# Reworked routing start, expert residual accumulation and split output projection in a pooled-mixer, MLA and hierarchical-MoE kernel

A Trainium2 kernel in Tile, reviewed for correctness before it was run.

## The reference

~~~python
import math
import jax, jax.numpy as jnp
from jax import lax
import numpy as np
D_MODEL = 1024
BATCH = 1
SEQ = 256
DEPTH = 2
CHUNK = 64
N_A = DEPTH // 2
N_B = DEPTH - N_A
EPS = 1e-6
POOL_WINDOWS = (2, 4, 8, 16)
N_POOL = len(POOL_WINDOWS)
POOL_GD = D_MODEL // N_POOL
N_HEADS = 8
QK_NOPE = 128
QK_ROPE = 64
V_DIM = 128
Q_RANK = 384
KV_RANK = 256
ROPE_THETA = 10000.0
ATTN_SCALE = 1.0 / math.sqrt(QK_NOPE + QK_ROPE)
Q_BLOCK = 128
N_GROUPS = 4
EXPERTS_PER_GROUP = 8
N_EXPERTS = N_GROUPS * EXPERTS_PER_GROUP
TOP_K = 2
D_EXPERT = 512
ROW_BLOCK = 256
kernel_name = "yoco_pool_mla_hier_moe"
def rms_norm(x, g):
    xf = x.astype(jnp.float32)
    y = xf * lax.rsqrt(jnp.mean(xf * xf, axis=-1, keepdims=True) + EPS)
    return (y * g.astype(jnp.float32)).astype(x.dtype)
def rope_tables(seq, dtype):
    half = QK_ROPE // 2
    inv = ROPE_THETA ** (-jnp.arange(half, dtype=jnp.float32) / half)
    ang = jnp.arange(seq, dtype=jnp.float32)[:, None] * inv[None, :]
    return jnp.cos(ang).astype(dtype), jnp.sin(ang).astype(dtype)
def apply_rope(x, cos, sin):
    half = QK_ROPE // 2
    x1, x2 = x[..., :half], x[..., half:]
    return jnp.concatenate([x1 * cos - x2 * sin, x2 * cos + x1 * sin], axis=-1)
def pool_mixer(h, w, b, scale):
    B, S, D = h.shape
    hg = h.reshape(B, S, N_POOL, POOL_GD).astype(jnp.float32)
    csum = jnp.pad(jnp.cumsum(hg, axis=1), ((0, 0), (1, 0), (0, 0), (0, 0)))
    t = jnp.arange(S)
    means = []
    for g, win in enumerate(POOL_WINDOWS):
        lo = jnp.maximum(t + 1 - win, 0)
        cnt = (t + 1 - lo).astype(jnp.float32)
        means.append((csum[:, 1:, g] - csum[:, lo, g]) / cnt[:, None])
    pooled = (jnp.stack(means, axis=2) - hg).astype(h.dtype)
    y = jnp.einsum('bsgc,gcd->bsgd', pooled, w) + b
    return y.reshape(B, S, D) * scale
def shared_kv(x, kv_in_norm, w_dkv, kv_norm, w_uk, w_uv, cos, sin):
    B, S, _ = x.shape
    hs = rms_norm(x, kv_in_norm)
    ckv = hs @ w_dkv
    c_kv = rms_norm(ckv[..., :KV_RANK], kv_norm)
    k_rope = apply_rope(ckv[..., KV_RANK:], cos, sin)
    k_nope = (c_kv @ w_uk).reshape(B, S, N_HEADS, QK_NOPE)
    v = (c_kv @ w_uv).reshape(B, S, N_HEADS, V_DIM)
    return k_nope, k_rope, v
def mla_attention(h, k_nope, k_rope, v, wq_down, q_norm, wq_up, wo, cos, sin):
    B, S, _ = h.shape
    cq = rms_norm(h @ wq_down, q_norm)
    q = (cq @ wq_up).reshape(B, S, N_HEADS, QK_NOPE + QK_ROPE)
    q_nope = q[..., :QK_NOPE]
    q_rope = apply_rope(q[..., QK_NOPE:], cos[:, None, :], sin[:, None, :])
    nb = S // Q_BLOCK
    qn_b = q_nope.reshape(B, nb, Q_BLOCK, N_HEADS, QK_NOPE).transpose(1, 0, 2, 3, 4)
    qr_b = q_rope.reshape(B, nb, Q_BLOCK, N_HEADS, QK_ROPE).transpose(1, 0, 2, 3, 4)
    k_chunk = jnp.arange(S) // CHUNK
    def attend(args):
        qn, qr, i = args
        s = (jnp.einsum('bqhd,bkhd->bhqk', qn, k_nope)
             + jnp.einsum('bqhr,bkr->bhqk', qr, k_rope)).astype(jnp.float32) * ATTN_SCALE
        q_chunk = (i * Q_BLOCK + jnp.arange(Q_BLOCK)) // CHUNK
        mask = k_chunk[None, :] <= q_chunk[:, None]
        s = jnp.where(mask[None, None], s, -jnp.inf)
        p = jax.nn.softmax(s, axis=-1).astype(v.dtype)
        return jnp.einsum('bhqk,bkhd->bqhd', p, v)
    o = lax.map(attend, (qn_b, qr_b, jnp.arange(nb)))
    o = o.transpose(1, 0, 2, 3, 4).reshape(B, S, N_HEADS * V_DIM)
    return o @ wo
def hier_moe(h, rg_w, rg_b, re_w, re_b, w_gate, w_up, w_down):
    B, S, D = h.shape
    T = B * S
    ht = h.reshape(T, D)
    gp = jax.nn.softmax((ht @ rg_w + rg_b).astype(jnp.float32), axis=-1)
    g_idx = jnp.argmax(gp, axis=-1)
    g_prob = jnp.take_along_axis(gp, g_idx[:, None], axis=-1)[:, 0]
    el = (ht @ re_w + re_b).astype(jnp.float32).reshape(T, N_GROUPS, EXPERTS_PER_GROUP)
    el = jnp.take_along_axis(el, g_idx[:, None, None], axis=1)[:, 0]
    top_p, top_i = lax.top_k(jax.nn.softmax(el, axis=-1), TOP_K)
    gates = g_prob[:, None] * top_p / jnp.sum(top_p, axis=-1, keepdims=True)
    expert_ids = (g_idx[:, None] * EXPERTS_PER_GROUP + top_i).astype(jnp.int32)
    N = T * TOP_K
    flat_e = expert_ids.reshape(N)
    flat_tok = jnp.arange(N, dtype=jnp.int32) // TOP_K
    flat_g = gates.reshape(N)
    order = jnp.argsort(flat_e, stable=True)
    sorted_e = flat_e[order]
    counts = jnp.bincount(flat_e, length=N_EXPERTS).astype(jnp.int32)
    padded = ((counts + ROW_BLOCK - 1) // ROW_BLOCK) * ROW_BLOCK
    pad_end = jnp.cumsum(padded)
    pad_start = pad_end - padded
    start = jnp.cumsum(counts) - counts
    dest = pad_start[sorted_e] + (jnp.arange(N, dtype=jnp.int32) - start[sorted_e])
    n_blocks = N // ROW_BLOCK + N_EXPERTS
    n_rows = n_blocks * ROW_BLOCK
    row_tok = jnp.zeros((n_rows,), jnp.int32).at[dest].set(flat_tok[order])
    row_w = jnp.zeros((n_rows,), jnp.float32).at[dest].set(flat_g[order])
    block_e = jnp.clip(jnp.searchsorted(pad_end, jnp.arange(n_blocks) * ROW_BLOCK, side='right'),
                       0, N_EXPERTS - 1).astype(jnp.int32)
    xb = ht[row_tok].reshape(n_blocks, ROW_BLOCK, D)
    def expert_block(args):
        xr, e = args
        return (jax.nn.silu(xr @ w_gate[e]) * (xr @ w_up[e])) @ w_down[e]
    y = lax.map(expert_block, (xb, block_e)).reshape(n_rows, D).astype(jnp.float32)
    out = jnp.zeros((T, D), jnp.float32).at[row_tok].add(y * row_w[:, None])
    return out.astype(h.dtype).reshape(B, S, D)
def setup_inputs(seed: int = 0) -> dict:
    key = jax.random.key(seed)
    ks = iter(jax.random.split(key, 32))
    f32 = jnp.float32
    def nrm(shape, fan_in):
        return jax.random.normal(next(ks), shape, f32) * (fan_in ** -0.5)
    def gain(shape):
        return 1.0 + 0.02 * jax.random.normal(next(ks), shape, f32)
    def small(shape, s=0.01):
        return s * jax.random.normal(next(ks), shape, f32)
    return {
        "x": jax.random.normal(next(ks), (BATCH, SEQ, D_MODEL), f32),
        "pool_norm": gain((N_A, D_MODEL)),
        "pool_w": nrm((N_A, N_POOL, POOL_GD, POOL_GD), POOL_GD),
        "pool_b": small((N_A, N_POOL, POOL_GD)),
        "pool_scale": gain((N_A, D_MODEL)),
        "kv_in_norm": gain((D_MODEL,)),
        "w_dkv": nrm((D_MODEL, KV_RANK + QK_ROPE), D_MODEL),
        "kv_norm": gain((KV_RANK,)),
        "w_uk": nrm((KV_RANK, N_HEADS * QK_NOPE), KV_RANK),
        "w_uv": nrm((KV_RANK, N_HEADS * V_DIM), KV_RANK),
        "attn_norm": gain((N_B, D_MODEL)),
        "wq_down": nrm((N_B, D_MODEL, Q_RANK), D_MODEL),
        "q_norm": gain((N_B, Q_RANK)),
        "wq_up": nrm((N_B, Q_RANK, N_HEADS * (QK_NOPE + QK_ROPE)), Q_RANK),
        "wo": nrm((N_B, N_HEADS * V_DIM, D_MODEL), N_HEADS * V_DIM),
        "ffn_norm": gain((DEPTH, D_MODEL)),
        "router_group_w": nrm((DEPTH, D_MODEL, N_GROUPS), D_MODEL),
        "router_group_b": small((DEPTH, N_GROUPS)),
        "router_expert_w": nrm((DEPTH, D_MODEL, N_EXPERTS), D_MODEL),
        "router_expert_b": small((DEPTH, N_EXPERTS)),
        "w_gate": nrm((DEPTH, N_EXPERTS, D_MODEL, D_EXPERT), D_MODEL),
        "w_up": nrm((DEPTH, N_EXPERTS, D_MODEL, D_EXPERT), D_MODEL),
        "w_down": nrm((DEPTH, N_EXPERTS, D_EXPERT, D_MODEL), D_EXPERT),
        "final_norm": gain((D_MODEL,)),
    }
def reference(x, pool_norm, pool_w, pool_b, pool_scale, kv_in_norm, w_dkv, kv_norm, w_uk, w_uv,
              attn_norm, wq_down, q_norm, wq_up, wo, ffn_norm, router_group_w, router_group_b,
              router_expert_w, router_expert_b, w_gate, w_up, w_down, final_norm):
    S = x.shape[1]
    cos, sin = rope_tables(S, x.dtype)
    k_nope = k_rope = v = None
    for l in range(DEPTH):
        if l < N_A:
            x = x + pool_mixer(rms_norm(x, pool_norm[l]), pool_w[l], pool_b[l], pool_scale[l])
        else:
            if l == N_A:
                k_nope, k_rope, v = shared_kv(x, kv_in_norm, w_dkv, kv_norm, w_uk, w_uv, cos, sin)
            j = l - N_A
            x = x + mla_attention(rms_norm(x, attn_norm[j]), k_nope, k_rope, v,
                                  wq_down[j], q_norm[j], wq_up[j], wo[j], cos, sin)
        x = x + hier_moe(rms_norm(x, ffn_norm[l]), router_group_w[l], router_group_b[l],
                         router_expert_w[l], router_expert_b[l], w_gate[l], w_up[l], w_down[l])
    return rms_norm(x, final_norm)
_drawn_inputs = setup_inputs
def setup_inputs(seed=0):
    import zlib
    import numpy as np
    out = dict(_drawn_inputs(seed))
    spreads = {}
    factors = {'pool_b': 3.36,
     'kv_in_norm': 6.262,
     'kv_norm': 8.0,
     'attn_norm': 5.256,
     'q_norm': 8.0,
     'router_group_b': 8.0,
     'router_expert_b': 3.828,
     'final_norm': 2.904}
    for name, (base, spread) in spreads.items():
        noise = np.random.default_rng([zlib.crc32(name.encode()), seed]).standard_normal(out[name].shape)
        drawn = base * np.exp(spread * noise) if base else spread * noise
        out[name] = __import__('jax').numpy.asarray(drawn.astype(out[name].dtype))
    for name, factor in factors.items():
        out[name] = (out[name] * factor).astype(out[name].dtype)
    return out
~~~

## The kernel before

This version passed the check below.

Parts that the change does not touch are left out, as marked.

~~~python
import math
from contextlib import ExitStack
import numpy as np
import concourse.bass as bass
import concourse.tile as tile
from concourse import mybir
from concourse.bass import ds
from concourse._compat import with_exitstack
F32 = mybir.dt.float32
BF16 = mybir.dt.bfloat16
F32R = mybir.dt.float32r
I32 = mybir.dt.int32
AF = mybir.ActivationFunctionType
OP = mybir.AluOpType
AX = mybir.AxisListType.X
P = 128
S = 256
D = 1024
DC = D // P
NH = 8
SCALE = 1.0 / math.sqrt(192.0)
EPS = 1e-6
WINDOWS = (2, 4, 8, 16)
NE = 32
CAP = 64
NPAIR = NE // 2
NQUAD = NE // 4
NB = 4
SLOTS = 22
NEG = -1e30
BIG = 1000.0
HIT = 1e30
WARM = (4, 5)
CHECK = 4
POOL_CHUNK = 0
MOE_CHUNK = (1, 1 + NPAIR * 12)
ATT_CHUNK = 1 + 2 * NPAIR * 12
END_CHUNK = ATT_CHUNK + 11
NCHUNK = END_CHUNK + 2 * 4
C_POOLG, C_KVG, C_QG, C_CKVG, C_CQG, C_FFN, C_PB, C_PS, C_FN, C_COS, C_SIN, C_RW = \
    0, 8, 16, 24, 26, 29, 45, 53, 61, 69, 133, 197
C_END = C_RW + 2 * 288 + 4
@with_exitstack
def trunk(ctx: ExitStack, tc: tile.TileContext, x_d, w_d, small_d, rows_d, out_d):
    nc = tc.nc
    V, A, G, T = nc.vector, nc.scalar, nc.gpsimd, nc.tensor
    cst = ctx.enter_context(tc.tile_pool(name="cst", bufs=1))
    wk = ctx.enter_context(tc.tile_pool(name="wk", bufs=1))
    pp = ctx.enter_context(tc.tile_pool(name="pp", bufs=1, space=bass.MemoryType.PSUM))
    ctx.enter_context(tc.manual_schedule())
    PS_BUFS = {"g": 1, "u": 1, "t": 2, "c": 4}
    SB_BUFS = {"b4": 2, "b2": 4, "b1": 2}
    def ps(tag):
        return pp.tile([P, 512], F32, name="ps_" + tag, tag=tag, bufs=PS_BUFS[tag])
    def sb(shape, name, tag=None, bufs=1, dt=F32):
        return wk.tile(shape, dt, name=name, tag=tag or name, bufs=SB_BUFS.get(tag, bufs))
    def tokens(name, dt=F32):
        return cst.tile([P, 512], dt, name=name, tag="x", bufs=5)
    xs = [[tokens("x") for _ in range(2)] for _ in range(2)]
    def x(i, a, n):
        return xs[i][a // 512][:, a % 512:a % 512 + n]
    for i in range(2):
        for hh in range(2):
            nc.sync.dma_start(xs[i][hh], x_d[i * P:(i + 1) * P, hh * 512:(hh + 1) * 512])
    xh = cst.tile([P, 2, D], F32R, name="xh")
    small = cst.tile([P, C_END], F32, name="small")
    nc.scalar.dma_start(small, small_d)
    rb = cst.tile([P, 2, 40], F32, name="rb")
    nc.scalar.dma_start(rb.rearrange("p l n -> p (l n)"),
                        bass.AP(tensor=rows_d.tensor, offset=rows_d.offset, ap=[[0, P], [1, 80]]))
    def pairs(l, qs, ks):
        return [MOE_CHUNK[l] + 12 * q + k for q in qs for k in ks]
    def layer(l, amid=()):
        ends = (NPAIR - 2, NPAIR - 1)
        return pairs(l, range(NPAIR - 2), range(12)) + pairs(l, ends[:1], range(8)) + list(amid) + \
            pairs(l, ends[1:], range(8)) + pairs(l, ends[:1], range(8, 12)) + [END_CHUNK + 4 * l + c for c in range(NB)]
    order = [POOL_CHUNK] + layer(0, [ATT_CHUNK])
# ... lines 78 to 81 left out
    def slot(dt=F32):
        return cst.tile([P, 2048], dt, name="slot", tag="slot", bufs=SLOTS)
# ... lines 84 to 88 left out
    def chunk(c):
        return where[c]
    def done(c, keep=False):
        del where[c]
        if keep:
            spare.append(c)
        else:
            load()
    def take(dt=F32):
        spare.pop()
        return slot(dt)
    def drop(n=1):
        spare.extend([None] * n)
# ... lines 102 to 105 left out
    load(SLOTS - 3)
    dif = sb([P, P], "dif", "b1")
    G.iota(dif, pattern=[[1, P]], base=0, channel_multiplier=-1, allow_small_or_imprecise_dtypes=True)
    td = sb([P, 384], "td", "b2")
    G.iota(td[:, 0:256], pattern=[[1, 256]], base=0, channel_multiplier=-1, allow_small_or_imprecise_dtypes=True)
    G.iota(td[:, 256:384], pattern=[[1, 128]], base=0, channel_multiplier=-1, allow_small_or_imprecise_dtypes=True)
    cnt = sb([P, 16], "cnt")
    G.iota(cnt, pattern=[[1, 16]], base=1, channel_multiplier=0, allow_small_or_imprecise_dtypes=True)
    slot_no = cst.tile([P, CAP], F32, name="slot_no")
    G.iota(slot_no, pattern=[[1, CAP]], base=int(BIG), channel_multiplier=0, allow_small_or_imprecise_dtypes=True)
    half = cst.tile([P, 2], F32, name="half")
    G.memset(half, -0.5)
    ident = cst.tile([P, P], F32, name="ident")
    V.tensor_scalar(ident, dif, 0.0, None, op0=OP.is_equal)
    tri = cst.tile([P, P], BF16, name="tri")
    V.tensor_scalar(tri, dif, 0.0, None, op0=OP.is_gt)
    ones_bf = cst.tile([P, P], BF16, name="ones_bf")
    V.memset(ones_bf, 1.0)
    match = cst.tile([P, 2, 8], F32, name="match")
    V.memset(match, 2 * HIT)
    def rsqrt(dst, src, scale):
        G.tensor_scalar(dst, src, scale, EPS, op0=OP.mult, op1=OP.add)
        G.tensor_tensor(dst, dst, half[:, 0:dst.shape[-1]], op=OP.pow)
    class Parts:
        def __init__(self, hi, lo):
            self.hi, self.lo = hi, lo
        def of(self, f):
            return Parts(f(self.hi), f(self.lo))
        def split(self, src):
            V.tensor_copy(self.hi, src)
            V.tensor_tensor(self.lo, src, self.hi.bitcast(F32), op=OP.subtract)
        def split_by(self, src, gains):
            n = range(gains.shape[-1])
            for f in n:
                A.mul(self.hi[:, f], src[:, f], gains[:, f:f + 1])
            for f in n:
                V.scalar_tensor_tensor(self.lo[:, f], src[:, f], gains[:, f:f + 1], self.hi[:, f].bitcast(F32),
                                       op0=OP.mult, op1=OP.subtract)
    def product(o, a, b, start=True, stop=True):
        T.matmul(o, a.hi, b.hi, start=start, stop=False)
        T.matmul(o, a.hi, b.lo, start=False, stop=False)
        T.matmul(o, a.lo, b.hi, start=False, stop=stop)
    band = band_slot[:, 0:1536].rearrange("p (w t) -> p w t", w=4)
    rc = sb([P, 4, 16], "rc", "b1")
    ahead = sb([P, 384], "ahead", "b2")
    V.tensor_scalar(ahead, td, 0.0, BIG, op0=OP.is_lt, op1=OP.mult)
    V.tensor_add(ahead, ahead, td)
    for w, win in enumerate(WINDOWS):
        V.tensor_scalar(rc[:, w], cnt, float(win), 1.0 / win, op0=OP.min, op1=OP.mult)
        V.tensor_scalar(band[:, w], ahead, float(win), 1.0 / win, op0=OP.is_lt, op1=OP.mult)
    V.reciprocal(rc, rc)
    V.tensor_mul(band[:, :, 0:16], band[:, :, 0:16], rc)
    for o in (0, 256):
        V.tensor_sub(band[:, :, o:o + P], band[:, :, o:o + P], ident[:, None, :].to_broadcast([P, 4, P]))
    acc = sb([P, 2, 2], "acc")
    rstd = sb([P, 2], "rstd_p")
    for i, (o, n) in enumerate(((0, 256), (256, 128))):
        for hh in range(2):
            junk = sb([P, 512], "junk", "b4")
            A.activation(junk, xs[i][hh], AF.Square, accum_out=acc[:, hh, i:i + 1])
        V.tensor_add(acc[:, 0, i:i + 1], acc[:, 0, i:i + 1], acc[:, 1, i:i + 1])
        rsqrt(rstd[:, i:i + 1], acc[:, 0, i:i + 1], 1.0 / D)
        V.tensor_scalar(band[:, :, o:o + n], band[:, :, o:o + n], rstd[:, i:i + 1], None, op0=OP.mult)
    def evac(k, dst, src):
        if k % 2:
# ... lines 171 to 173 left out
    def by_row(col, dst):
        for hh in range(2):
            p = ps("t")
            for k in range(4):
                c = col + 4 * hh + k
                T.transpose(p[:, k * P:(k + 1) * P], small[:, c:c + 1].to_broadcast([P, P]), ident)
            A.copy(dst[:, hh * 512:(hh + 1) * 512], p)
        return dst
    bias_b, scale_b = by_row(C_PB, rows_slot[:, 0:D]), by_row(C_PS, rows_slot[:, D:])
    G.tensor_tensor(bias_b, bias_b, scale_b, op=OP.mult)
    pooled = pooled_slot.rearrange("p (c t) -> p c t", c=DC)
    for w in range(4):
        p = ps("c")
        for j in range(2):
            c = 2 * w + j
            T.matmul(p[:, j * 256:(j + 1) * 256], x(0, c * P, P), band[:, w, 0:256],
                     start=True, stop=False, skip_group_check=True)
            T.matmul(p[:, j * 256 + P:(j + 1) * 256], x(1, c * P, P), band[:, w, 256:384],
                     start=False, stop=True, skip_group_check=True)
        for j in range(2):
            c = 2 * w + j
            g = small[:, C_POOLG + c:C_POOLG + c + 1]
            if j:
                A.mul(pooled[:, c], p[:, j * 256:(j + 1) * 256], g)
            else:
                V.tensor_scalar(pooled[:, c], p[:, j * 256:(j + 1) * 256], g, None, op0=OP.mult)
    for l in range(2):
        w = small[:, C_RW + 288 * l:C_RW + 288 * (l + 1)].rearrange("p (k n) -> p k n", n=36)
        g = small[:, C_FFN + 8 * l:C_FFN + 8 * l + 8]
        G.tensor_tensor(w, w, g[:, :, None].to_broadcast([P, DC, 36]), op=OP.mult)
    G.memset(small[:, C_RW + 576:C_END], 0.0)
    pw = chunk(POOL_CHUNK)
    for i in range(2):
        for hh in range(2):
            G.tensor_tensor(xs[i][hh], xs[i][hh], bias_b[:, hh * 512:(hh + 1) * 512], op=OP.add)
    for i in range(2):
        for hh in range(2):
# ... lines 211 to 217 left out
            V.tensor_mul(tt, p, scale_b[:, hh * 512:(hh + 1) * 512])
            xx = xs[i][hh]
            V.tensor_add(xx, xx, tt)
    load(3)
    done(POOL_CHUNK)
    class Route:
        pass
    def route_start(l):
        r = Route()
        r.l = l
        r.ss, r.xT = [None] * 2, [None] * 2
        r.rstd = sb([P, 2], f"rstd{l}")
        r.lg = sb([P, 2, 40], "lg")
        r.g8 = sb([P, 2, 8], "g8")
        r.e8 = sb([P, 2, 8], "e8")
        r.el = sb([P, 2, NE], "el")
        r.mb = sb([P, 2, NE], "mb", dt=BF16)
        r.gw = sb([P, 2, NE], "gw")
        r.pos = sb([P, 2, NE], "pos")
        r.acc = [[ps("c") for _ in range(2)] for _ in range(2)]
        return r
    def warm(n):
        p = ps("u")
        for _ in range(n):
            T.matmul(p, tri, tri[:, 0:1].to_broadcast([P, 512]), start=True, stop=True)
    def route_half(r, i, hh):
        if hh == 0:
            r.ss[i] = sb([P, 2], "accf", bufs=2)
            r.xT[i] = sb([P, 2, 512], "xT", "b4")
        A.activation(r.xT[i][:, hh], xs[i][hh], AF.Square, accum_out=r.ss[i][:, hh:hh + 1])
        p = ps("t")
        for k in range(4):
            kk = 4 * hh + k
            T.transpose(p[:, k * P:(k + 1) * P], x(i, kk * P, P), ident)
        V.tensor_copy(r.xT[i][:, hh], p)
    def route_block(r, i):
        l = r.l
        V.tensor_add(r.ss[i][:, 0:1], r.ss[i][:, 0:1], r.ss[i][:, 1:2])
        rsqrt(r.rstd[:, i:i + 1], r.ss[i][:, 0:1], 1.0 / D)
        p = ps("t")
        for k in range(DC):
            c = C_RW + 288 * l + 36 * k
            T.matmul(p[:, 0:40], r.xT[i][:, k // 4, k % 4 * P:(k % 4 + 1) * P], small[:, c:c + 40], start=k == 0, stop=k == DC - 1)
        for hh in range(2):
            A.mul(xh[:, i, hh * 512:(hh + 1) * 512], xs[i][hh], r.rstd[:, i:i + 1])
        for hh in range(2):
            T.matmul(r.acc[i][hh], ident, xs[i][hh], start=True, stop=False, skip_group_check=True)
        yield
        lg, g8, e8, el = r.lg[:, i], r.g8[:, i], r.e8[:, i], r.el[:, i]
        V.scalar_tensor_tensor(lg, p[:, 0:40], r.rstd[:, i:i + 1], rb[:, l], op0=OP.mult, op1=OP.add)
        V.max(g8, lg[:, 32:40])
        V.tensor_copy(match[:, 0, 0:1], g8[:, 0:1])
        t8 = sb([P, 8], "t8", bufs=2)
        V.match_replace(t8, match[:, 0], lg[:, 32:40], HIT)
        V.tensor_scalar(t8[:, 0:4], t8[:, 0:4], HIT, NEG, op0=OP.is_lt, op1=OP.mult)
        V.tensor_tensor(el.rearrange("p (g e) -> p g e", e=8), lg[:, 0:32].rearrange("p (g e) -> p g e", e=8),
                        t8[:, 0:4, None].to_broadcast([P, 4, 8]), op=OP.add)
        V.max(e8, el)
        V.tensor_copy(match[:, 1, 0:2], e8[:, 0:2])
        t32 = sb([P, NE], "t32", "row", 1)
        V.match_replace(t32, match[:, 1], el, HIT)
        V.tensor_scalar(r.mb[:, i], t32, HIT, None, op0=OP.is_ge)
        yield
    def lower_x(r, i):
        for hh in range(2):
            xx = xs[i][hh]
            xs[i][hh] = tokens("xl", F32R)
            V.scalar_tensor_tensor(xs[i][hh], xx, r.rstd[:, i:i + 1], xh[:, i, hh * 512:(hh + 1) * 512].bitcast(F32),
                                   op0=OP.mult, op1=OP.subtract)
    def gates(r, i):
        nm = sb([P, 2], "nm", bufs=2)
        V.tensor_scalar(nm[:, 0:1], r.e8[:, i, 0:1], -1.0, None, op0=OP.mult)
        V.tensor_scalar(nm[:, 1:2], r.g8[:, i, 0:1], -1.0, None, op0=OP.mult)
        ex = sb([P, NE], "ex", "row", 1)
        A.activation(ex, r.el[:, i], AF.Exp, bias=nm[:, 0:1])
        eg = sb([P, 8], "eg", bufs=2)
        sm = sb([P, 2], "smg", bufs=2)
        A.activation(eg, r.lg[:, i, 32:40], AF.Exp, bias=nm[:, 1:2], accum_out=sm[:, 0:1])
        V.scalar_tensor_tensor(ex, ex, 1.0, r.mb[:, i], op0=OP.mult, op1=OP.mult, accum_out=sm[:, 1:2])
        V.tensor_mul(sm[:, 0:1], sm[:, 0:1], sm[:, 1:2])
        V.reciprocal(sm[:, 0:1], sm[:, 0:1])
        V.tensor_scalar(r.gw[:, i], ex, sm[:, 0:1], None, op0=OP.mult)
    def route_end(r, split):
        warm(WARM[0])
        mb = r.mb
        p = ps("t")
        T.matmul(p[:, 0:NE], tri, mb[:, 0], start=True, stop=True)
        T.matmul(p[:, NE:2 * NE], ones_bf, mb[:, 0], start=True, stop=False)
        T.matmul(p[:, NE:2 * NE], tri, mb[:, 1], start=False, stop=True)
        T.matmul(p[:, 2 * NE:3 * NE], ones_bf, mb[:, 0], start=True, stop=False)
        T.matmul(p[:, 2 * NE:3 * NE], ones_bf, mb[:, 1], start=False, stop=True)
        V.scalar_tensor_tensor(r.pos, mb, BIG, p[:, 0:2 * NE].rearrange("p (i e) -> p i e", i=2),
                               op0=OP.mult, op1=OP.add)
        r.first = prepare(r, 0)
        most = sb([P, 1], "most")
        V.tensor_reduce(most, p[:, 2 * NE:3 * NE], axis=AX, op=OP.max)
        for i in split:
            lower_x(r, i)
        warm(WARM[1])
        gather(r, r.first, 0, late=len(split) > 0)
        for i in split:
            gates(r, i)
        gather(r, r.first, 1)
        r.flag = sb([P, 1], "flag", dt=I32)
        V.tensor_scalar(r.flag, most, float(CAP), None, op0=OP.is_gt)
        r.go = r.el
        V.scalar_tensor_tensor(r.go, r.pos, BIG + CAP, r.gw, op0=OP.is_ge, op1=OP.mult)
        nm = sb([P, 1], "silu")
        A.activation(nm, half[:, 0:1], AF.Silu)
    def prepare(r, q):
        h = Route()
        h.sel = sb([P, 2, 4 * CAP], "sel", dt=F32R)
        for i in range(2):
            V.tensor_tensor(h.sel[:, i].rearrange("p (e c) -> p e c", e=4), slot_no[:, None, :].to_broadcast([P, 4, CAP]),
                            r.pos[:, i, 4 * q:4 * q + 4, None].to_broadcast([P, 4, CAP]), op=OP.is_equal)
        h.xg = [None, None]
        return h
    def upper_x(i, a, n):
        return xh[:, i, a:a + n]
    def gather(r, h, hh, late=False):
        h.xg[hh] = sb([P, 4, 4 * CAP], "xg", "b4")
        banks = [ps("t"), ps("t")] if late else [None] * 2
        steps = [(m, k, w) for m in range(2) for k in range(2) for w in (upper_x, x)]
        if late:
            steps.sort(key=lambda t: t[2] is x)
        for m, k, w in steps:
            banks[m] = banks[m] or ps("t")
            kk = 4 * hh + 2 * m + k
            for i in range(2):
                T.matmul(banks[m][:, k * 256:(k + 1) * 256], w(i, kk * P, P), h.sel[:, i],
                         start=w is upper_x and i == 0 and k == 0, stop=w is x and i == 1, skip_group_check=True)
            if w is x and k == 1:
                c = C_FFN + 8 * r.l + 4 * hh + 2 * m
                V.tensor_tensor(h.xg[hh][:, 2 * m:2 * m + 2], banks[m].rearrange("p (k s) -> p k s", k=2),
                                small[:, c:c + 2, None].to_broadcast([P, 2, 4 * CAP]), op=OP.mult)
    def gate_slots(r, h, q):
        p = ps("t")
        for e in range(4):
            for i in range(2):
                T.matmul(p[e % 2 * CAP:(e % 2 + 1) * CAP, e // 2:e // 2 + 1],
                         h.sel[:, i, e * CAP:(e + 1) * CAP].bitcast(F32), r.gw[:, i, 4 * q + e:4 * q + e + 1],
                         start=i == 0, stop=i == 1, skip_group_check=True)
        h.gate = sb([P, 2], "gates", bufs=2)
        A.copy(h.gate, p[:, 0:2])
    def turn_slots(h):
        p = ps("t")
        for j in range(2):
            for i in range(2):
                T.transpose(p[:, (2 * j + i) * P:(2 * j + i + 1) * P], h.sel[:, i, j * P:(j + 1) * P].bitcast(F32), ident)
        h.selT = sb([P, 2, 2, P], "selT", dt=F32R)
        A.copy(h.selT.rearrange("p j i t -> p (j i t)"), p)
    def experts(r, before_last, during):
        l = r.l
        st = Route()
        st.nxt, st.pend, st.h = r.first, None, None
        def flush():
            if st.pend:
                st.pend()
            st.pend = None
        def up(q):
            last = q == NPAIR - 1
            base = MOE_CHUNK[l] + 12 * q
            j = q % 2
            if j == 0:
                st.h = st.nxt
            h = st.h
            s0 = 2 * j * CAP
            g, u = ps("g"), ps("u")
            for k in range(DC):
                w = chunk(base + k)
                for n in range(2):
                    for e in range(2):
                        T.matmul((g, u)[n][e * CAP:(e + 1) * CAP], h.xg[k // 4][:, k % 4, s0 + e * CAP:s0 + (e + 1) * CAP],
                                 w[:, e * 1024 + n * 512:e * 1024 + n * 512 + 512], start=k == 0, stop=k == DC - 1)
                done(base + k, keep=l == 0 and (q == NPAIR - 2 or last and k == 0))
                if k == 2 and j == 0:
                    gate_slots(r, h, q // 2)
                if k == 0 and j == 1 and not last:
                    st.nxt = prepare(r, q // 2 + 1)
            sg = sb([P, 512], "sg", "b2")
            A.activation(sg, g, AF.Silu)
            V.scalar_tensor_tensor(sg, sg, h.gate[:, j:j + 1], u, op0=OP.mult, op1=OP.mult)
            flush()
            if j == 0:
                turn_slots(h)
            elif not last:
                gather(r, st.nxt, 0)
            pt = ps("g")
            for f in range(4):
                T.transpose(pt[:, f * P:(f + 1) * P], sg[:, f * P:(f + 1) * P], ident)
            hT = sb([P, 4, P], "hT", "b2")
            for n in range(2):
                evac(n, hT[:, 2 * n:2 * n + 2].rearrange("p f s -> p (f s)"), pt[:, n * 256:(n + 1) * 256])
            if j == 1 and not last:
                gather(r, st.nxt, 1)
            return hT, h.selT[:, j]
        def two_parts(p, n):
            hi, lo = (sb([P, n], "y", "b2", dt=F32R) for _ in range(2))
            A.copy(hi, p)
            V.tensor_tensor(lo, p, hi.bitcast(F32), op=OP.subtract)
            return hi, lo
        def scatter(c, n, ys, selT, last=False):
            for i in range(2):
                o = r.acc[i][c // 2][:, c % 2 * 256:c % 2 * 256 + n]
                for m, y in enumerate(ys[c]):
                    T.matmul(o, selT[:, i], y, start=False, stop=last and m == 1, skip_group_check=True)
            if last:
                for i in range(2):
                    evac(c + i, x(i, c * 256, 256), r.acc[i][c // 2][:, c % 2 * 256:(c % 2 + 1) * 256])
        def down(q, hT, selT):
            base = MOE_CHUNK[l] + 12 * q
            ys = []
            for n in range(2):
                p = ps("t")
                for f in range(4):
                    w = chunk(base + 8 + 2 * n + f // 2)
                    for e in range(2):
                        o = e * 1024 + f % 2 * 512
                        T.matmul(p[e * CAP:(e + 1) * CAP], hT[:, f, e * CAP:(e + 1) * CAP], w[:, o:o + 512],
                                 start=f == 0, stop=f == 3)
                    if f % 2:
                        done(base + 8 + 2 * n + f // 2)
                        if n == 1 and f == 1:
                            scatter(0, 512, ys, selT)
                ys += [two_parts(p, 512), None]
            st.pend = lambda: scatter(2, 512, ys, selT)
        def down_last(hT, selT):
            ys = []
            for c in range(NB):
                w = chunk(END_CHUNK + 4 * l + c)
                p = ps("t")
                for f in range(4):
                    for e in range(2):
                        T.matmul(p[e * CAP:(e + 1) * CAP, 0:256], hT[:, f, e * CAP:(e + 1) * CAP],
                                 w[:, e * 1024 + f * 256:e * 1024 + f * 256 + 256], start=f == 0, stop=f == 3)
                done(END_CHUNK + 4 * l + c)
                if c == 0:
                    flush()
                ys.append(two_parts(p[:, 0:256], 256))
                if c:
                    scatter(c - 1, 256, ys, selT, last=True)
                during(c)
            scatter(NB - 1, 256, ys, selT, last=True)
            for c in range(NB, NB + 4):
                during(c)
        for q in range(NPAIR - 2):
            if q == CHECK:
                flush()
                overflow(r)
            down(q, *up(q))
        first = up(NPAIR - 2)
        for i in range(2):
            xs[i] = [tokens("x") for _ in range(2)]
        before_last()
        second = up(NPAIR - 1)
        down(NPAIR - 2, *first)
        down_last(*second)
    def overflow(r):
        l = r.l
        v = nc.values_load(r.flag[0:1, 0:1], min_val=0, max_val=1)
        sums, hk = (sb([P, P], n, "b1") for n in ("sums", "hk"))
        w, hs, hT = (sb([P, 512], n, "b2") for n in ("wov", "hso", "hTo"))
        gate, gain = sb([P, 2, 1], "gate"), sb([P, 1], "gain")
        g, u, pt = ps("g"), ps("u"), ps("t")
        with tc.If(v > 0):
            with tc.For_i(0, NPAIR, 1) as q, tc.For_i(0, 2, 1) as e:
# ... lines 484 to 487 left out
                for i in range(2):
                    V.memset(hs, 0.0)
                    for p in (g, u):
                        T.matmul(p, ident, hs, start=True, stop=False, skip_group_check=True)
                    for hh in range(2):
                        with tc.For_i(0, 4, 1) as k:
                            V.tensor_tensor(sums, xh[:, i, ds(k * P + hh * 512, P)].bitcast(F32),
                                            xs[i][hh][:, ds(k * P, P)].bitcast(F32), op=OP.add)
                            V.tensor_copy(gain, small[:, ds(k + (C_FFN + 8 * l + 4 * hh), 1)])
                            T.transpose(pt[:, 0:P], sums, ident)
                            V.tensor_scalar(hk, pt[:, 0:P], gain, None, op0=OP.mult)
                            for n, p in enumerate((g, u)):
                                weights(k + 4 * hh, n)
                                T.matmul(p, hk, w, start=False, stop=False, skip_group_check=True)
                    A.activation(hs, g, AF.Silu)
                    V.scalar_tensor_tensor(hs, hs, gate[:, i], u, op0=OP.mult, op1=OP.mult)
                    for f in range(4):
                        T.transpose(pt[:, f * P:(f + 1) * P], hs[:, f * P:(f + 1) * P], ident)
                    A.copy(hT, pt)
                    for n in range(2):
                        for f in range(4):
                            weights(8 + 2 * n + f // 2, f % 2)
                            T.matmul(r.acc[i][n], hT[:, f * P:(f + 1) * P], w, start=False, stop=False,
                                     skip_group_check=True)
    aw = [ATT_CHUNK + n for n in range(11)]
# ... lines 513 to 525 left out
    def qrope(f):
        return cut(6, 1024 + 512 * f, 512) if f < 2 else cut(2, 1536, 512)
    def wo(h, hh):
        return cut(7 + 2 * hh + h // 4, h % 4 * 512, 512)
    folds = [[(k * 320, 320, C_KVG + 4 * n + k) for k in range(4)] +
# ... lines 531 to 533 left out
    def upper(n):
        parts[n] = Parts(take(F32R), take(F32R))
        for o, m, g in folds[n]:
# ... lines 537 to 539 left out
            else:
                A.mul(hi, w, small[:, g:g + 1])
    def lower(n, halves=(0, 1)):
        for o, m, g in folds[n]:
            if o // 1024 not in halves:
# ... lines 545 to 557 left out
    def project(c):
# ... lines 559 to 594 left out
        if c == NB + 2:
            att.skv = latent(ckv, 256, "kv", during=lambda: lower(3, (0,)))
            upper(6)
    def down(banks, w, n, ks):
        for k in ks:
            for i in range(2):
                product(banks[i][:, 0:n], att.xT.of(lambda t: t[:, i, k]), w(k), start=k == 0, stop=k == DC - 1)
    def latent(src, n, name, junk=None, during=lambda: None):
        ss = sb([P, 2], "ss" + name)
        for i in range(2):
# ... lines 605 to 610 left out
    def attention():
# ... lines 612 to 712 left out
        def head(b, n, j):
            return 2 * j + n if b == 0 else n // 2 * 4 + 2 * j + n % 2
        def scores(b, banks, ns):
            nk = (b + 1) * P
            for n in ns:
                for j in range(512 // nk):
                    at = [(head(b, n + m, j), banks[n + m][:, j * nk:(j + 1) * nk]) for m in range(2)]
                    for h, o in at:
                        T.matmul(o, qnT[:, h, b * P:(b + 1) * P], kT[:, h, 0:nk], start=True, stop=False)
                    for m, (h, o) in enumerate(at):
                        rows = slice(64 * m, 64 * m + 64)
                        T.matmul(o, qrT[rows, b, h // 2], krT[rows, 0:nk], start=False, stop=True)
        e1s = take().rearrange("p (n m) -> p n m", n=4)
        def soft(b, n, p):
# ... lines 727 to 729 left out
            V.memset(p3[0:64, :, nk - 64:nk], NEG)
            m = sb([P, hb, 1], "m", bufs=2)
            V.tensor_reduce(m, p3, axis=AX, op=OP.max)
            V.tensor_scalar(m, m, sq[:, b:b + 1], -1.0, op0=OP.mult, op1=OP.mult)
            e = (e1s[:, n] if b else sb([P, 512], "e", "b2")).rearrange("p (h t) -> p h t", h=hb)
            sm = sb([P, hb, 1], "sm", bufs=6)
            for j in range(hb):
                A.activation(e[:, j], p3[:, j], AF.Exp, bias=m[:, j], scale=sq[:, b:b + 1], accum_out=sm[:, j])
            return e, sm
        def over(es):
            e, sm = es
            V.reciprocal(sm, sm)
            G.tensor_tensor(e, e, sm.to_broadcast(list(e.shape)), op=OP.mult)
            return e
        def turn(e, n):
            p = ps("t")
            ef = e.rearrange("p h t -> p (h t)")
            for j in range(4):
                T.transpose(p[:, j * P:(j + 1) * P], ef[:, j * P:(j + 1) * P], ident)
            evac(n, ef, p)
            return ef.rearrange("p (j t) -> p j t", j=4)
# ... lines 751 to 753 left out
                h = head(b, n, j)
                for kb in range(nb):
                    T.matmul(po[h // 4][:, h % 4 * P:(h % 4 + 1) * P], v[:, kb, h * P:(h + 1) * P],
                             eT[:, j * nb + kb], start=kb == 0, stop=kb == nb - 1)
        def evacuate(po):
            for hh in range(2):
                oT[hh].split(po[hh].rearrange("p (h t) -> p h t", h=4))
        def out_proj(b, banks, then={}):
            for hh in range(2):
                for h in range(NH):
                    product(banks[hh], oT[h // 4].of(lambda w: w[:, h % 4]), wo(h, hh), start=h == 0, stop=h == NH - 1)
                    if b and h % 4 == 3:
                        drop(2)
                        give(2)
                    if (hh, h) in then:
                        then[hh, h]()
                xx = xs[b][hh]
                V.tensor_add(xx, xx, banks[hh])
        def values(i, hh, n):
            p = ps("t")
            for f in range(2):
                product(p, cT.of(lambda w: w[:, f, i * P:(i + 1) * P]),
                        uv(f).of(lambda w: w[:, hh * 512:(hh + 1) * 512]), start=f == 0, stop=f == 1)
            evac(n, v[:, i, hh * 512:(hh + 1) * 512], p)
        s0 = [ps("g"), ps("u")]
        scores(0, s0, (0,))
        e0 = [soft(0, n, p) for n, p in enumerate(s0)]
# ... lines 781 to 795 left out
        for n in range(2):
            weigh(0, eT[n], n, po)
        oT = [Parts(*(sb([P, 4, P], "oT", "b2", dt=F32R) for _ in range(2))) for _ in range(2)]
        scores(1, s1, (2,))
        drop(2)
# ... lines 801 to 808 left out
        eT = []
        out_proj(0, [ps("g"), ps("u")], {(n // 2, 4 * (n % 2) + 3): lambda n=n: eT.append(turn(e1[n][0], n)) for n in range(4)})
        po = [ps("c"), ps("c")]
        for n in range(4):
            weigh(1, eT[n], n, po)
        drop(2)
        give(2)
        evacuate(po)
        r = route_start(1)
        route_half(r, 0, 0)
        route_half(r, 0, 1)
        stages = route_block(r, 0)
        out_proj(1, [ps("g"), ps("u")], {(0, 0): lambda: next(stages), (0, 1): lambda: next(stages),
                                         (0, 3): lambda: lower_x(r, 0), (0, 5): lambda: gates(r, 0),
                                         (1, 2): lambda: route_half(r, 1, 0)})
        route_half(r, 1, 1)
        list(route_block(r, 1))
        route_end(r, (1,))
        return r
    fin = Route()
    def final_gain():
        fin.g = by_row(C_FN, slot()[:, 0:D])
        fin.acc = sb([P, 2, NB], "acca")
    def finish(c):
        b = c - 1
        if 0 <= b < NB:
            for i in range(2):
                xx = x(i, b * 256, 256)
                if b == NB - 1 and i == 0:
                    junk = sb([P, 256], "junkv", "b1")
                    V.scalar_tensor_tensor(junk, xx, 1.0, xx, op0=OP.mult, op1=OP.mult, accum_out=fin.acc[:, i, b:b + 1])
                else:
                    junk = sb([P, 256], "junka", "b1")
                    A.activation(junk, xx, AF.Square, accum_out=fin.acc[:, i, b:b + 1])
                if b < NB - 1:
                    G.tensor_tensor(xx, xx, fin.g[:, b * 256:(b + 1) * 256], op=OP.mult)
    r = route_start(0)
    for i in range(2):
        route_half(r, i, 0)
        route_half(r, i, 1)
    stages = [route_block(r, i) for i in range(2)]
    for stage in stages:
        next(stage)
    for i in range(2):
        lower_x(r, i)
    for stage in stages:
        next(stage)
    for i in range(2):
        gates(r, i)
# ... lines 858 to 860 left out
    experts(r, final_gain, finish)
    rstd = sb([P, 2], "rstd_o")
    acc = sb([P, 2, 1], "acca2")
    V.tensor_reduce(acc, fin.acc, axis=AX, op=OP.add)
    rsqrt(rstd, acc[:, :, 0], 1.0 / D)
    for i in range(2):
        xx = x(i, 768, 256)
        V.scalar_tensor_tensor(xx, xx, rstd[:, i:i + 1], fin.g[:, 768:], op0=OP.mult, op1=OP.mult)
        xx = x(i, 512, 256)
        V.tensor_scalar(xx, xx, rstd[:, i:i + 1], None, op0=OP.mult)
        nc.sync.dma_start(out_d[i * P:(i + 1) * P, 512:], xs[i][1])
        A.mul(xs[i][0], xs[i][0], rstd[:, i:i + 1])
        nc.scalar.dma_start(out_d[i * P:(i + 1) * P, 0:512], xs[i][0])
def rows_by(w, n=P):
    return w.reshape(-1, n, w.shape[-1]).transpose(1, 0, 2)
def packed(v):
# ... lines 877 to 887 left out
    dkv, qdn = rows_by(v["w_dkv"]), rows_by(v["wq_down"][0])
    up = rows_by(v["wq_up"][0]).reshape(P, 3, NH, 192)
    nope, rope = up[..., :128].reshape(P, 3, 1024), up[..., 128:].reshape(P, 3, 512)
    for n in range(2):
# ... lines 892 to 922 left out
def kernel(**inputs):
# ... lines 924 to 929 left out
    args = [nc.dram_tensor(n, a.shape, F32, kind="ExternalInput").ap() for n, a in arrays.items()]
    out = nc.dram_tensor("out", (S, D), F32, kind="ExternalOutput").ap()
# ... lines 932 to 936 left out
~~~

## The change

The change shortens the PE-critical stretch between attention and the experts. The last half of the output projection is finished in two 256-column pieces, so that squares, transposes and router logits can start on the first piece. The second half of the first gather moves into the first expert pair. The residual is no longer put into the accumulators by fp32 identity matmuls before routing; it is rebuilt later from the normalised high and low parts with a diagonal of 1/rstd, and the first scatter opens each accumulator bank.

~~~diff
--- before.py
+++ after.py
@@ -29,9 +29,9 @@
 SLOTS = 22
 NEG = -1e30
 BIG = 1000.0
 HIT = 1e30
-WARM = (4, 5)
+WARM = (8, 4)
 CHECK = 4
 POOL_CHUNK = 0
 MOE_CHUNK = (1, 1 + NPAIR * 12)
 ATT_CHUNK = 1 + 2 * NPAIR * 12
@@ -140,12 +140,12 @@
                 A.mul(self.hi[:, f], src[:, f], gains[:, f:f + 1])
             for f in n:
                 V.scalar_tensor_tensor(self.lo[:, f], src[:, f], gains[:, f:f + 1], self.hi[:, f].bitcast(F32),
                                        op0=OP.mult, op1=OP.subtract)
-    def product(o, a, b, start=True, stop=True):
-        T.matmul(o, a.hi, b.hi, start=start, stop=False)
-        T.matmul(o, a.hi, b.lo, start=False, stop=False)
-        T.matmul(o, a.lo, b.hi, start=False, stop=stop)
+    def product(o, a, b, start=True, stop=True, skip=False):
+        T.matmul(o, a.hi, b.hi, start=start, stop=False, skip_group_check=skip)
+        T.matmul(o, a.hi, b.lo, start=False, stop=False, skip_group_check=skip)
+        T.matmul(o, a.lo, b.hi, start=False, stop=stop, skip_group_check=skip)
     band = band_slot[:, 0:1536].rearrange("p (w t) -> p w t", w=4)
     rc = sb([P, 4, 16], "rc", "b1")
     ahead = sb([P, 384], "ahead", "b2")
     V.tensor_scalar(ahead, td, 0.0, BIG, op0=OP.is_lt, op1=OP.mult)
@@ -224,9 +224,9 @@
         pass
     def route_start(l):
         r = Route()
         r.l = l
-        r.ss, r.xT = [None] * 2, [None] * 2
+        r.ss, r.xT, r.parts, r.lp = ([None] * 2 for _ in range(4))
         r.rstd = sb([P, 2], f"rstd{l}")
         r.lg = sb([P, 2, 40], "lg")
         r.g8 = sb([P, 2, 8], "g8")
         r.e8 = sb([P, 2, 8], "e8")
@@ -239,30 +239,38 @@
     def warm(n):
         p = ps("u")
         for _ in range(n):
             T.matmul(p, tri, tri[:, 0:1].to_broadcast([P, 512]), start=True, stop=True)
-    def route_half(r, i, hh):
-        if hh == 0:
-            r.ss[i] = sb([P, 2], "accf", bufs=2)
-            r.xT[i] = sb([P, 2, 512], "xT", "b4")
-        A.activation(r.xT[i][:, hh], xs[i][hh], AF.Square, accum_out=r.ss[i][:, hh:hh + 1])
+    def route_part(r, i, a, n):
+        if a == 0:
+            r.ss[i] = sb([P, 3], "accf", bufs=2)
+            r.xT[i] = sb([P, D], "xT", "b4")
+            r.parts[i] = 0
+            r.lp[i] = None
+        j = r.parts[i]
+        A.activation(r.xT[i][:, a:a + n], x(i, a, n), AF.Square, accum_out=r.ss[i][:, j:j + 1])
+        r.parts[i] += 1
         p = ps("t")
-        for k in range(4):
-            kk = 4 * hh + k
-            T.transpose(p[:, k * P:(k + 1) * P], x(i, kk * P, P), ident)
-        V.tensor_copy(r.xT[i][:, hh], p)
-    def route_block(r, i):
+        for k in range(n // P):
+            T.transpose(p[:, k * P:(k + 1) * P], x(i, a + k * P, P), ident)
+        V.tensor_copy(r.xT[i][:, a:a + n], p[:, 0:n])
+    def logits(r, i, ks):
+        if r.lp[i] is None:
+            r.lp[i] = ps("t")
+        for k in ks:
+            c = C_RW + 288 * r.l + 36 * k
+            T.matmul(r.lp[i][:, 0:40], r.xT[i][:, k * P:(k + 1) * P], small[:, c:c + 40], start=k == 0, stop=k == DC - 1)
+    def route_block(r, i, ks=range(DC)):
         l = r.l
-        V.tensor_add(r.ss[i][:, 0:1], r.ss[i][:, 0:1], r.ss[i][:, 1:2])
-        rsqrt(r.rstd[:, i:i + 1], r.ss[i][:, 0:1], 1.0 / D)
-        p = ps("t")
-        for k in range(DC):
-            c = C_RW + 288 * l + 36 * k
-            T.matmul(p[:, 0:40], r.xT[i][:, k // 4, k % 4 * P:(k % 4 + 1) * P], small[:, c:c + 40], start=k == 0, stop=k == DC - 1)
+        ss = r.ss[i]
+        V.tensor_add(ss[:, 0:1], ss[:, 0:1], ss[:, 1:2])
+        if r.parts[i] > 2:
+            V.tensor_add(ss[:, 0:1], ss[:, 0:1], ss[:, 2:3])
+        rsqrt(r.rstd[:, i:i + 1], ss[:, 0:1], 1.0 / D)
+        logits(r, i, ks)
+        p = r.lp[i]
         for hh in range(2):
             A.mul(xh[:, i, hh * 512:(hh + 1) * 512], xs[i][hh], r.rstd[:, i:i + 1])
-        for hh in range(2):
-            T.matmul(r.acc[i][hh], ident, xs[i][hh], start=True, stop=False, skip_group_check=True)
         yield
         lg, g8, e8, el = r.lg[:, i], r.g8[:, i], r.e8[:, i], r.el[:, i]
         V.scalar_tensor_tensor(lg, p[:, 0:40], r.rstd[:, i:i + 1], rb[:, l], op0=OP.mult, op1=OP.add)
         V.max(g8, lg[:, 32:40])
@@ -277,10 +285,10 @@
         t32 = sb([P, NE], "t32", "row", 1)
         V.match_replace(t32, match[:, 1], el, HIT)
         V.tensor_scalar(r.mb[:, i], t32, HIT, None, op0=OP.is_ge)
         yield
-    def lower_x(r, i):
-        for hh in range(2):
+    def lower_x(r, i, halves=(0, 1)):
+        for hh in halves:
             xx = xs[i][hh]
             xs[i][hh] = tokens("xl", F32R)
             V.scalar_tensor_tensor(xs[i][hh], xx, r.rstd[:, i:i + 1], xh[:, i, hh * 512:(hh + 1) * 512].bitcast(F32),
                                    op0=OP.mult, op1=OP.subtract)
@@ -311,14 +319,15 @@
         r.first = prepare(r, 0)
         most = sb([P, 1], "most")
         V.tensor_reduce(most, p[:, 2 * NE:3 * NE], axis=AX, op=OP.max)
         for i in split:
-            lower_x(r, i)
+            lower_x(r, i, (0,))
         warm(WARM[1])
         gather(r, r.first, 0, late=len(split) > 0)
         for i in split:
+            lower_x(r, i, (1,))
+        for i in split:
             gates(r, i)
-        gather(r, r.first, 1)
         r.flag = sb([P, 1], "flag", dt=I32)
         V.tensor_scalar(r.flag, most, float(CAP), None, op0=OP.is_gt)
         r.go = r.el
         V.scalar_tensor_tensor(r.go, r.pos, BIG + CAP, r.gw, op0=OP.is_ge, op1=OP.mult)
@@ -333,12 +342,13 @@
         h.xg = [None, None]
         return h
     def upper_x(i, a, n):
         return xh[:, i, a:a + n]
-    def gather(r, h, hh, late=False):
-        h.xg[hh] = sb([P, 4, 4 * CAP], "xg", "b4")
+    def gather(r, h, hh, late=False, ms=(0, 1)):
+        if 0 in ms:
+            h.xg[hh] = sb([P, 4, 4 * CAP], "xg", "b4")
         banks = [ps("t"), ps("t")] if late else [None] * 2
-        steps = [(m, k, w) for m in range(2) for k in range(2) for w in (upper_x, x)]
+        steps = [(m, k, w) for m in ms for k in range(2) for w in (upper_x, x)]
         if late:
             steps.sort(key=lambda t: t[2] is x)
         for m, k, w in steps:
             banks[m] = banks[m] or ps("t")
@@ -389,9 +399,11 @@
                     for e in range(2):
                         T.matmul((g, u)[n][e * CAP:(e + 1) * CAP], h.xg[k // 4][:, k % 4, s0 + e * CAP:s0 + (e + 1) * CAP],
                                  w[:, e * 1024 + n * 512:e * 1024 + n * 512 + 512], start=k == 0, stop=k == DC - 1)
                 done(base + k, keep=l == 0 and (q == NPAIR - 2 or last and k == 0))
-                if k == 2 and j == 0:
+                if q == 0 and k in (1, 2):
+                    gather(r, h, 1, ms=(k - 1,))
+                if k == 4 and j == 0:
                     gate_slots(r, h, q // 2)
                 if k == 0 and j == 1 and not last:
                     st.nxt = prepare(r, q // 2 + 1)
             sg = sb([P, 512], "sg", "b2")
@@ -415,13 +427,13 @@
             hi, lo = (sb([P, n], "y", "b2", dt=F32R) for _ in range(2))
             A.copy(hi, p)
             V.tensor_tensor(lo, p, hi.bitcast(F32), op=OP.subtract)
             return hi, lo
-        def scatter(c, n, ys, selT, last=False):
+        def scatter(c, n, ys, selT, first=False, last=False):
             for i in range(2):
                 o = r.acc[i][c // 2][:, c % 2 * 256:c % 2 * 256 + n]
                 for m, y in enumerate(ys[c]):
-                    T.matmul(o, selT[:, i], y, start=False, stop=last and m == 1, skip_group_check=True)
+                    T.matmul(o, selT[:, i], y, start=first and m == 0, stop=last and m == 1, skip_group_check=True)
             if last:
                 for i in range(2):
                     evac(c + i, x(i, c * 256, 256), r.acc[i][c // 2][:, c % 2 * 256:(c % 2 + 1) * 256])
         def down(q, hT, selT):
@@ -437,11 +449,11 @@
                                  start=f == 0, stop=f == 3)
                     if f % 2:
                         done(base + 8 + 2 * n + f // 2)
                         if n == 1 and f == 1:
-                            scatter(0, 512, ys, selT)
+                            scatter(0, 512, ys, selT, first=q == 0)
                 ys += [two_parts(p, 512), None]
-            st.pend = lambda: scatter(2, 512, ys, selT)
+            st.pend = lambda: scatter(2, 512, ys, selT, first=q == 0)
         def down_last(hT, selT):
             ys = []
             for c in range(NB):
                 w = chunk(END_CHUNK + 4 * l + c)
@@ -459,11 +471,24 @@
                 during(c)
             scatter(NB - 1, 256, ys, selT, last=True)
             for c in range(NB, NB + 4):
                 during(c)
+        def tokens_back():
+            div = sb([P, 2], "div", "rstd_p", 1)
+            V.reciprocal(div, r.rstd)
+            dg = Parts(*(sb([P, 2, P], "dg", "b1", dt=F32R) for _ in range(2)))
+            for i in range(2):
+                V.tensor_scalar(dg.hi[:, i], ident, div[:, i:i + 1], None, op0=OP.mult)
+                V.scalar_tensor_tensor(dg.lo[:, i], ident, div[:, i:i + 1], dg.hi[:, i].bitcast(F32),
+                                       op0=OP.mult, op1=OP.subtract)
+            for i in range(2):
+                for hh in range(2):
+                    xp = Parts(upper_x(i, hh * 512, 512), x(i, hh * 512, 512))
+                    product(r.acc[i][hh], dg.of(lambda w: w[:, i]), xp, start=False, stop=False, skip=True)
         for q in range(NPAIR - 2):
             if q == CHECK:
                 flush()
+                tokens_back()
                 overflow(r)
             down(q, *up(q))
         first = up(NPAIR - 2)
         for i in range(2):
@@ -759,17 +784,23 @@
             for hh in range(2):
                 oT[hh].split(po[hh].rearrange("p (h t) -> p h t", h=4))
         def out_proj(b, banks, then={}):
             for hh in range(2):
-                for h in range(NH):
-                    product(banks[hh], oT[h // 4].of(lambda w: w[:, h % 4]), wo(h, hh), start=h == 0, stop=h == NH - 1)
-                    if b and h % 4 == 3:
+                turns = [(h, 0, 512) for h in range(NH)]
+                if b and hh:
+                    turns[4:] = [(h, a, 256) for a in (0, 256) for h in range(4, NH)]
+                for h, a, n in turns:
+                    end = a + n == 512
+                    product(banks[hh][:, a:a + n], oT[h // 4].of(lambda w: w[:, h % 4]),
+                            wo(h, hh).of(lambda w: w[:, a:a + n]), start=h == 0, stop=h == NH - 1, skip=True)
+                    if b and h % 4 == 3 and end:
                         drop(2)
                         give(2)
-                    if (hh, h) in then:
+                    if (hh, h) in then and end:
                         then[hh, h]()
-                xx = xs[b][hh]
-                V.tensor_add(xx, xx, banks[hh])
+                    if h == NH - 1:
+                        xx = x(b, hh * 512 + a, n)
+                        V.tensor_add(xx, xx, banks[hh][:, a:a + n])
         def values(i, hh, n):
             p = ps("t")
             for f in range(2):
                 product(p, cT.of(lambda w: w[:, f, i * P:(i + 1) * P]),
@@ -814,16 +845,19 @@
         drop(2)
         give(2)
         evacuate(po)
         r = route_start(1)
-        route_half(r, 0, 0)
-        route_half(r, 0, 1)
+        route_part(r, 0, 0, 512)
+        route_part(r, 0, 512, 512)
         stages = route_block(r, 0)
         out_proj(1, [ps("g"), ps("u")], {(0, 0): lambda: next(stages), (0, 1): lambda: next(stages),
                                          (0, 3): lambda: lower_x(r, 0), (0, 5): lambda: gates(r, 0),
-                                         (1, 2): lambda: route_half(r, 1, 0)})
-        route_half(r, 1, 1)
-        list(route_block(r, 1))
+                                         (1, 2): lambda: route_part(r, 1, 0, 512),
+                                         (1, 6): lambda: route_part(r, 1, 512, 256)})
+        logits(r, 1, range(4))
+        route_part(r, 1, 768, 256)
+        logits(r, 1, (4, 5))
+        list(route_block(r, 1, (6, 7)))
         route_end(r, (1,))
         return r
     fin = Route()
     def final_gain():
@@ -843,10 +877,10 @@
                 if b < NB - 1:
                     G.tensor_tensor(xx, xx, fin.g[:, b * 256:(b + 1) * 256], op=OP.mult)
     r = route_start(0)
     for i in range(2):
-        route_half(r, i, 0)
-        route_half(r, i, 1)
+        route_part(r, i, 0, 512)
+        route_part(r, i, 512, 512)
     stages = [route_block(r, i) for i in range(2)]
     for stage in stages:
         next(stage)
     for i in range(2):
~~~

## The check

The check is the build for the chip, then a run in the instruction-level simulator with its race detector on. The run must end, and the outputs must be finite and agree with the reference within bounds. The ways it can end:

A. it passes
B. a data race: two accesses to the same memory (SBUF, PSUM or DRAM) that nothing orders, a PSUM bank conflict among them
C. a semaphore race: a wait that different increments can meet, or an increment or clear that is not ordered with a wait and can change what the wait sees
D. deadlock or hang: instructions wait on each other for ever, whether the build finds the cycle, the simulator stops, or the run times out
E. NaN or inf turns up in an output or on the way
F. wrong values: finite, but they differ from the reference by more than the check allows
G. a read of memory that was never written or still holds another tile's data, or an access out of bounds
H. the build refuses the kernel: no space, an operand or instruction that the hardware rules do not allow, or a check of the builder such as low-precision accumulation
I. the chip stops the program with an error

## The review, before the run

**Accumulators `r.acc` (tag "c", four banks), highest risk.** The opening matmul `T.matmul(r.acc[i][hh], ident, xs[i][hh], start=True…)` is gone, so another write must open all four banks.
- `scatter(0, 512, ys, selT, first=q == 0)` covers `acc[0][0]` and `acc[1][0]`. The pending `scatter(2, 512, …, first=q == 0)` covers `acc[0][1]` and `acc[1][1]`.
- Each covers 128 tokens by 512 columns and starts only at `m == 0`. The lambda's `q` is the parameter of `down`, so it does not drift.
- `flush()` in `up(1)` issues the pending scatter. `flush(); tokens_back()` at `q == CHECK` (4) therefore adds to opened banks, and `overflow` follows it.
- No other "c" tile appears between `route_start` and the first scatter in the code shown.

**Residual value.** At CHECK, `xs` still holds the "xl" tiles; they are replaced only after `up(NPAIR - 2)`. `xh` holds fp32r(x·rstd) and xl holds the remainder.
- `dg.hi + dg.lo` is 1/rstd on the diagonal, and the off-diagonals are 0·div − 0 = 0.
- `product` drops only the lo·lo term, so the precision is that of the other split products. rstd is positive and finite.
- All operands are F32R and written by F32R-output instructions.

**`dg`, `div` slots.** `dg` is [P,2,128], 1 KiB, the size `junka` already gives tag "b1". Its two tiles fill the two slots.
- `sums` and `hk` inside the `If` then wait for the PE reads of `dg`. The "b2" tiles `w`, `hs`, `hTo` already do this behind `hT` and `y`.
- `div` uses the old `rstd_p` slot. `accf` grows from 8 to 12 bytes, which the 32-byte padding absorbs.

**Split output projection, the place that deserves the least trust.** For `b == 1, hh == 1` the turns are h0–3 at 512 columns, h4–7 at columns 0:256, then h4–7 at 256:512.
- `start` falls only on h0, full width. Later pieces accumulate on set bits.
- `V.tensor_add` reads columns 0:256 before PE writes columns 256:512 of the same bank. Tile's dependency tracking orders accesses to one bank. The earlier kernel already did this in `scatter(..., last=True)` followed by `evac`. `skip=True` covers the group check.
- `drop(2)`/`give(2)` are gated by `end`, so they fire four times as before, after the last use of each `wo` pair.
- `(1, 6)` fires at turn (6, 256, 256), after `x(1, 512, 256)` was updated at h7, a=0.
- `route_part(r, 1, 768, 256)` comes after the last add.

**Sum of squares.** Layer 1, i=1 has three parts in columns 0, 1 and 2, and `r.parts[i] > 2` adds the third. The other blocks use two columns, and column 2 is never read.

**Logits bank (tag "t", two slots).** `lp[1]` opens at k=0 in `logits(r, 1, range(4))`. It stays open across one transpose tile and closes at k=7, so at most two are live. In layer 0 `lp[0]` and `lp[1]` fill both slots and are read before `route_end` asks for one. `xT` slices are copied before their k is used.

**Deferred gather.** At q=0, `ms=(0,)` after k=1 allocates `xg[1]` and fills columns 0:2; `ms=(1,)` after k=2 fills 2:4. First use is k=4.
- `lower_x(r, i, (1,))` in `route_end` precedes it, and the first gather reads only half 0.
- `sel` has one buffer and is next written at q=1, after these reads in code order.
- `gate_slots` at k=4 still precedes the use of `h.gate`.

**Token tiles (tag "x", five slots).** Four are live, and each `lower_x` step takes one and frees one. Later `xs` tiles come after all xl reads.

**Deadlock.** Every wait points to an instruction earlier in code order for the slots of `t`, `x` and the `b1` tiles. None of these tags asks for a slot whose holder is released later.

**Warm-up.** `WARM` only changes the number of matmuls into an unread "u" tile.

Chances: A 88%, B 3%, C 1%, D 2%, E 1%, F 2%, G 1%, H 2%, I 0%.

Forecast: A.

## The result

The version passed the check. It also gave the right result on a Trainium2 chip.

## Which parts matter

Each of these was run through the same check:

- the change without its part at lines 463 to 771 (from `for q in range(NPAIR - 2):`) of the kernel before: gave wrong values ("output 0 (1, 256, 1024): relative error 1.415e+00 (under 2e-2 is asked for); farthest at (0, 22, 46): -8.841712951660156 for 13.008145332336426")

## Why

**Opening the four accumulator banks.** The old opener, `T.matmul(r.acc[i][hh], ident, xs[i][hh], start=True, ...)`, is gone. The first `scatter` now opens each bank with `start=first and m == 0`.
- At `q == 0`, `scatter(0, 512, ...)` opens `acc[0][0]` and `acc[1][0]`. The pending `scatter(2, 512, ...)` opens the other two when `up(1)` calls `flush()`.
- Each opening matmul covers 128 partitions and all 512 columns, so its start touches no other live sum. The Trainium skill's PSUM page says a starting matmul clears the written bits of its bank over the quadrants it writes, and a later one without start adds where the bit is set.
- Had `start=first` been written without `m == 0`, the low part would have overwritten the high part's product.

**Returning the residual.** At `q == CHECK`, `flush()`, then `tokens_back()`, then `overflow(r)` run in code order. All four banks are open, and `xs` still holds the low parts, because new token tiles are made only after `up(NPAIR - 2)`.
- `product(r.acc[i][hh], dg.of(...), xp, start=False, ...)` adds (1/rstd)·(x·rstd), omitting only the low-by-low term.
- With `CHECK` at 0, the first scatter would later have overwritten this sum.

**What the run with a part left out shows.** Without lines 463 to 771, the relative error was 1.415e+00, farthest at token 22. That part holds both the `tokens_back` call and the new `out_proj`, so the run does not separate them by construction.
- The token helps. Keeping the old `out_proj` makes the `(1, 6)` hook read `x(1, 512, 256)` before the attention output is added. That concerns block 1, tokens 128 to 255.
- Token 22 is in block 0. Its slot positions come from `tri` and `mb[0]` alone, so its error points to the missing residual.
- The output is RMS-normalised, so an error near the square root of two fits a vector of about the right length and nearly unrelated direction. This is an inference.

**The split output projection.** For `b and hh`, the turns are h0 to h3 at full width, h4 to h7 on columns 0:256, then h4 to h7 on 256:512.
- `start=h == 0` occurs once per bank, at full width. A start at h4 of the second piece would have lost that piece's h0 to h3 sum.
- The add of columns 0:256 and the next PE writes share a bank; bank-level dependency tracking orders them.
- `(hh, h) in then and end` fires the `(1, 6)` hook once, after the first piece's add. Without `end` it would also fire before that add. It would then count four parts, and the last would index column 3 of the three-column `accf`. Not run.

**The deferred gather.** At `q == 0`, `gather(r, h, 1, ms=(k - 1,))` runs after k=1 and k=2, and `xg[1]` is first read at k=4.
- `if 0 in ms` keeps the second call from making a new tile whose columns 0:2 would be unwritten.
- For layer 1, block 1, `lower_x(r, i, (1,))` runs earlier, in `route_end`. Without it the gather would be handed the whole token, in an F32 tile, instead of the F32R low part. Not run.

**Sum of squares.** Layer 1, block 1 has three parts. `if r.parts[i] > 2` adds the third column only where it was written.

**Not settled.** No run isolates the out_proj split, the deferred gather, the split logits or the new `WARM` values. Whether the `tc.If(v > 0)` branch was taken is not shown, nor is the precision margin below 2e-2.

## On a chip

The version did give the right result on a Trainium2 chip, so the simulator's pass carried over for that run. The Trainium skill's PSUM page says misuse of the written bits gives wrong numbers without an error, and two engines meeting in one bank and quadrant end with an error status. The overflow branch, if these inputs did not take it, stays open on the chip; nothing shown says whether they did.

## The review in hindsight

The forecast was right. The deciding step was the count of openers: two banks by `scatter(0, 512, ..., first=q == 0)`, two by the pending `scatter(2, 512, ...)`, all four before `flush(); tokens_back()` at `q == CHECK`. The remark that `xs` still holds the "xl" tiles then completed the residual argument. The run without the part that holds `tokens_back` and the new `out_proj` gave wrong values, which fits the residual argument; it kept the new openers, so it did not test them.

The `out_proj` check was also sound: it placed `(1, 6)` at turn (6, 256, 256), after the first add, and found the only `start` at h0.

One step was thin. "Every wait points to an instruction earlier in code order" was not worked out for all tags. The review worked out only some of them, chiefly `t`, `x` and the `b1` tiles. The pass shows no deadlock, but the review did not derive that in full.

## What to carry to other kernels

When the matmul that opens a PSUM accumulation is moved or removed, list every bank and find the write that starts it in every quadrant that later writes add to, before any write that adds. When a residual is restored later from split parts, check that those parts are still in their tiles and that every bank is open by then; leaving out the part that held this step gave a relative error of 1.415. When a result is finished in pieces so that readers can start early, check that each hook fires once and after the add of its own piece.
